# A change to a kernel

A Trainium2 kernel in raw Bass. Each change is traced through the code before it is run; then its result is given, and at the end why.

## The inputs

From the reference program:

~~~python
D_MODEL = 2048
BATCH = 1
SEQ = 256
DEPTH = 1
HEAD_DIM = 64
A_HEADS = 16
A_KV_HEADS = 4
A_WINDOW = 128
A_BLOCK = 128
B_HEADS = 8
B_BLOCK = 256
B_TOPK = 3
B_QCHUNK = 32
C_HEADS = 8
C_LATENT = 128
IDX_HEADS = 8
IDX_DIM = 32
C_TOPK_MAX = 256
C_QCHUNK = 128
REL_BUCKETS = 32
REL_MAX_DIST = 2048
N_ATTN_HEADS = A_HEADS + B_HEADS + C_HEADS
PEER_HEADS = 8
PEER_KEYS = 128
PEER_N = PEER_KEYS * PEER_KEYS
PEER_QDIM = 256
PEER_TOPK = 16
PEER_TCHUNK = 128
EPS = 1e-6
NEG = -1e30
IN_SPLITS = (A_HEADS * HEAD_DIM, A_KV_HEADS * HEAD_DIM, A_KV_HEADS * HEAD_DIM,
             B_HEADS * HEAD_DIM, B_HEADS * HEAD_DIM, B_HEADS * HEAD_DIM,
             C_HEADS * HEAD_DIM, C_LATENT, IDX_HEADS * IDX_DIM, IDX_DIM, IDX_HEADS,
             D_MODEL, D_MODEL, D_MODEL)
IN_COLS = sum(IN_SPLITS)
kernel_name = "hybrid_gated_swa_moba_dsa_peer"
_drawn_inputs = setup_inputs
def setup_inputs(seed: int = 0) -> dict:
    key = jax.random.key(seed)
    ks = jax.random.split(key, 18)
    def nrm(k, shape, scale):
        return jax.random.normal(k, shape, jnp.float32) * scale
    L = DEPTH
    return {
        "x": nrm(ks[0], (BATCH, SEQ, D_MODEL), 1.0),
        "rel_bias": nrm(ks[1], (REL_BUCKETS, N_ATTN_HEADS), 0.5),
        "g_mix": 1.0 + nrm(ks[2], (L, D_MODEL), 0.02),
        "w_in": nrm(ks[3], (L, D_MODEL, IN_COLS), D_MODEL ** -0.5),
        "a_sinks": nrm(ks[4], (L, A_HEADS), 0.5),
        "c_lat_gain": 1.0 + nrm(ks[5], (L, C_LATENT), 0.02),
        "c_w_uk": nrm(ks[6], (L, C_LATENT, C_HEADS, HEAD_DIM), C_LATENT ** -0.5),
        "c_w_uv": nrm(ks[7], (L, C_LATENT, C_HEADS, HEAD_DIM), C_LATENT ** -0.5),
        "w_br_a": nrm(ks[8], (L, A_HEADS * HEAD_DIM, D_MODEL), (A_HEADS * HEAD_DIM) ** -0.5),
        "w_br_b": nrm(ks[9], (L, B_HEADS * HEAD_DIM, D_MODEL), (B_HEADS * HEAD_DIM) ** -0.5),
        "w_br_c": nrm(ks[10], (L, C_HEADS * HEAD_DIM, D_MODEL), (C_HEADS * HEAD_DIM) ** -0.5),
        "w_out": nrm(ks[11], (L, D_MODEL, D_MODEL), D_MODEL ** -0.5),
        "g_ffn": 1.0 + nrm(ks[12], (L, D_MODEL), 0.02),
        "peer_w_q": nrm(ks[13], (L, D_MODEL, PEER_HEADS * PEER_QDIM), D_MODEL ** -0.5),
        "peer_sub_keys": nrm(ks[14], (L, PEER_HEADS, 2, PEER_KEYS, PEER_QDIM // 2), (PEER_QDIM // 2) ** -0.5),
        "peer_u": nrm(ks[15], (L, PEER_N, D_MODEL), D_MODEL ** -0.5),
        "peer_v": nrm(ks[16], (L, PEER_N, D_MODEL), 0.25),
        "g_final": 1.0 + nrm(ks[17], (D_MODEL,), 0.02),
    }
def setup_inputs(seed=0):
    import zlib
    import numpy as np
    out = dict(_drawn_inputs(seed))
    spreads = {}
    factors = {'a_sinks': 23.462, 'c_lat_gain': 5.347, 'g_ffn': 10.319, 'g_final': 7.969}
    for name, (base, spread) in spreads.items():
        noise = np.random.default_rng([zlib.crc32(name.encode()), seed]).standard_normal(out[name].shape)
        drawn = base * np.exp(spread * noise) if base else spread * noise
        out[name] = __import__('jax').numpy.asarray(drawn.astype(out[name].dtype))
    for name, factor in factors.items():
        out[name] = (out[name] * factor).astype(out[name].dtype)
    return out
~~~

## The kernel

This version passes the check below. Parts that the changes do not touch are left out, as marked.

~~~python
import math
from contextlib import ExitStack
import numpy as np
import concourse.bass as bass
from concourse import mybir
F32 = mybir.dt.float32
FR = mybir.dt.float32r
U32 = mybir.dt.uint32
ALU = mybir.AluOpType
ACT = mybir.ActivationFunctionType
AX = mybir.AxisListType
P = 128
T, D = 256, 2048
NT = T // P
NK = D // P
# ... lines 16 to 40 left out
NRAW, NHL = 4, 2
FIRST_COLS = [CL, IK, IQ, IQ + P, KA, KA + P, VA, VA + P] + [KB + P * j for j in range(4)] + [VB + P * j for j in range(4)]
N_FIRST = len(FIRST_COLS)
PAIRS = 16
# ... lines 45 to 47 left out
N_BR = N_FIRST + 4 * PAIRS
N_OUT = N_BR + NK
# ... lines 50 to 60 left out
WQ_TURN = tuple(WQ_AT[:u + 1].count(kib) for u, kib in enumerate(WQ_AT))
ACT_GROUP_AT = {at: n for n, at in enumerate([(8, k) for k in (3, 4, 6, 8, 10, 12, 14)] + [(9, k) for k in (0, 2, 4, 7, 9, 11, 14)]
                                             + [(10, k) for k in (0, 3, 5, 8, 11, 13)] + [(11, 1)])}
DVE_GROUP_AT = {at: n for n, at in enumerate([(9, k) for k in (1, 5, 9, 14)] + [(10, k) for k in (1, 5, 9, 14)] + [(11, k) for k in (1, 5, 9)])}
# ... lines 65 to 70 left out
N_EARLY = 12
N_LATE = NU - N_EARLY
# ... lines 73 to 90 left out
    return sum(1 for at in EARLY if at <= (u, k) and not on_pool(*at) and not on_pe(*at))
def pe_dots(u, k):
    return sum(1 for at in EARLY if at <= (u, k) and on_pe(*at))
def pool_dots(u, k):
    return sum(1 for at in EARLY if at <= (u, k) and on_pool(*at))
# ... lines 96 to 112 left out
FREED, SLOT = slot_order()
def pick_plan():
# ... lines 115 to 123 left out
    for u in range(N_EARLY):
        open_at = [k for k in range(PTOP) if (u > 0 or k > 2) and not on_pe(u, k) and not on_pool(u, k)]
        count = STEPS_BY_UNIT[u]
        for n, k in enumerate(open_at):
# ... lines 128 to 139 left out
def bucket_onehots():
# ... lines 141 to 146 left out
    for n, keep in enumerate([(d >= 0) & (d < A_WINDOW), d >= 0]):
        out[np.where(keep, bucket, BUCKETS), n, np.arange(384)] = 1.0
    return out
def build(nc, x, rel_bias, g_mix, w_in, a_sinks, c_lat_gain, c_w_uk, c_w_uv, w_br_a, w_br_b, w_br_c,
          w_out, g_ffn, peer_w_q, peer_sub_keys, peer_u, peer_v, g_final, out):
    ctx = ExitStack()
    K = 1024
    base = 16896
    def at(name, kib, shape, dt=F32):
# ... lines 156 to 163 stand in the diff
    raw_wide = raw[:, :, :, :].rearrange("p s (a b) c -> p s a (b c)", b=WIDE // P)
    gates = at("gates", 96, [P, PAIRS * 3 * T])
    yT = at("yT", 144, [P, NK * T])
    kT = at("kT", 160, [P, 12 * T])
    vals = at("vals", 172, [P, NT, V_COLS])
    q_st = at("q_st", 182, [P, 2, T])
    k_st = at("k_st", 184, [P, 2, T])
    bias_st = at("bias_st", 186, [P, 2, 2, T])
    cbias = at("cbias", 190, [P, 2, 3 * P])
    dsa_mask = at("dsa_mask", 193, [P, 3 * P])
    probs = at("probs", 194.5, [P, 2, 2, 3 * P])
    pT = at("pT", 200.5, [P, 2, 3 * P])
    o_st = at("o_st", 203.5, [P, NT, P])
    ident = at("ident", 204.5, [P, P])
    sinkb = at("sinkb", 207, [P, A_HEADS])
    stat = at("stat", 207.0625, [P, 7, 8])
    smax = at("smax", 207.3125, [P, 2, 2, NT, 2])
    rsum = at("rsum", 207.375, [P, 2, NT, 2])
    esink = at("esink", 207.40625, [P, 2, NT, 2])
    xin = at("xin", 96, [P, NT, D])
    junk0 = at("junk0", 112, [P, D])
    ikz = at("ikz", 120, [P, 4, T])
    iqT = at("iqT", 124, [P, 2, T])
    ikwT = at("ikwT", 126, [P, T])
    iw = at("iw", 127, [P, NT, IDX_HEADS])
# ... lines 189 to 201 left out
    mg_hi = at("mg_hi", 160, [P, NK * T], FR)
    mg_lo = at("mg_lo", 176, [P, NK * T], FR)
# ... lines 204 to 238 left out
    pre = [at(f"pre{i}", kib, [P, 4, GTOK, PKEYS]) for i, kib in enumerate((192, 152, 128))]
# ... lines 240 to 253 left out
    row_ring = [at(f"row_ring{i}", kib, [P, D]) for i, kib in enumerate(ROW_AT)]
    v_raw = [at(f"v_raw{i}", kib, [P, D]) for i, kib in enumerate(V_AT)]
    v_lo = [at(f"v_lo{i}", kib, [P, D], FR) for i, kib in enumerate(V_AT)]
    v_hi = [at(f"v_hi{i}", kib, [P, D], FR) for i, kib in enumerate(VH_AT)]
    c_hi = [at(f"c_hi{i}", kib, [P, NT, P], FR) for i, kib in enumerate((205, 202, 88, 89))]
    c_lo = [at(f"c_lo{i}", kib, [P, NT, P], FR) for i, kib in enumerate((206, 204, 90, 91))]
    x1f = [at(f"x1f{t}", kib, [P, D]) for t, kib in enumerate((72, 8))]
    gfin = at("gfin", 16, [P, D])
    outst = [at(f"outst{t}", kib, [P, D]) for t, kib in enumerate((128, 168))]
    ps = ctx.enter_context(nc.psum_tensor("ps", [P, 8, 512], F32))
    J, S_BANK, O_BANK, T_BANK, PT_BANK = 0, 2, 4, 5, 6
# ... lines 265 to 272 left out
    const_in = sem("const_in")
    sink_in = sem("sink_in")
    uk_in = sem("uk_in")
    raw_in = [sem(f"raw_in{i}") for i in range(NRAW)]
    wq_in = {kib: sem(f"wq{kib}_in") for kib in sorted(set(WQ_AT))}
    ident_ok = sem("ident_ok")
    pads_ok = sem("pads_ok")
    relx_ok = sem("relx_ok")
    hi_done = sem("hi_done")
    lo_done = sem("lo_done")
    blk_done = sem("blk_done")
    evac_done = sem("evac_done")
    SSQ = {0: 1, 1: 2, 2: 3, 4: 5, 5: 7}
    sq_ok = sem("sq_ok")
    ssq_ok = sem("ssq_ok")
    ve_ok = sem("ve_ok")
    rt_ok = sem("rt_ok")
    xn_ok = sem("xn_ok")
    pre_pe = sem("pre_pe")
    pre_ev = sem("pre_ev")
    bias_out = sem("bias_out")
    bias_sk = sem("bias_sk")
    xt_pe = sem("xt_pe")
    xt_hi = sem("xt_hi")
# ... lines 297 to 401 left out
    br_v = [(w[0].rearrange("(k p) c -> p k c", p=P), k0, k1)
            for w, k0, k1 in ((w_br_a, 0, 8), (w_br_b, 8, 12), (w_br_c, 12, 16))]
# ... lines 404 to 408 left out
    def span(start, size):
        return slice(start, start + size) if isinstance(start, int) else bass.ds(start, size)
    def wait(eng, s, value):
        if not isinstance(value, int) or value > 0:
            eng.wait_ge(s, value)
    def gate_on(eng, s, value, passed):
        if isinstance(value, int):
            return wait(eng, s, value)
# ... lines 417 to 422 left out
    def hi_slot(b):
        return b % NHL if b < PKEYS // 2 else b % RING
# ... lines 425 to 443 left out
    def landed(n0, j):
        if isinstance(n0, int):
            return W_INC * ((n0 + j) // NRAW + 1)
        return (W_INC // NRAW) * n0 + W_INC * (j // NRAW + 1)
    block = ctx.enter_context(nc.Block())
    @block.sync
    def _(sp):
# ... lines 451 to 455 left out
        for n, c in enumerate(FIRST_COLS):
            wait(sp, lo_done, n - NRAW + 1)
            sp.dma_start(raw[:, n % NRAW], w_in_v[:, :, c:c + P]).then_inc(raw_in[n % NRAW], W_INC)
        def body(kind, i, b):
# ... lines 460 to 462 left out
            for j, c in enumerate(cols):
                sp.wait_ge(lo_done, 8 * b + (N_FIRST + j - NRAW + 1))
                sp.dma_start(raw[:, j % NRAW], w_in_v[:, :, span(c, P)]).then_inc(raw_in[j % NRAW], W_INC)
        attention_bodies(sp, body)
        def branch(i):
            for j in range(NRAW):
                sp.wait_ge(lo_done, NRAW * i + (N_BR + j - NRAW + 1))
                for v, k0, k1 in br_v:
                    sp.dma_start(raw[:, j, k0:k1], v[:, :, span(P * NRAW * i + P * j, P)]).then_inc(raw_in[j], W_INC // 3)
        peeled(sp, NK // NRAW, branch)
        def project(i):
            for j in range(NRAW):
                sp.wait_ge(lo_done, NRAW * i + (N_OUT + j - NRAW + 1))
                sp.dma_start(raw_wide[:, j], w_out_v[:, NRAW * j:NRAW * (j + 1), span(WIDE * i, WIDE)]).then_inc(raw_in[j], W_INC)
# ... lines 477 to 479 left out
        sp.dma_start(gffn[:, :], g_ffn.to_broadcast([P, D])).then_inc(x1_in, 16)
# ... lines 481 to 494 left out
        for u in range(6, PH):
            sp.wait_ge(blk_done, N_WQ + 2 * (u - 6) + 2)
# ... lines 497 to 509 left out
        for n in range(RING, PKEYS):
# ... lines 511 to 516 left out
            if n == 3 * V_FEW + RING - 1:
                sp.dma_start(gfin[:, :], g_final.rearrange("(a d) -> a d", a=1).to_broadcast([P, D])).then_inc(fin_in, 16)
# ... lines 519 to 525 left out
    def _(pool):
# ... lines 527 to 532 left out
        def mask_bias(g):
            pool.wait_ge(b_in[g % 2], 16 * (g // 2 + 1))
            pool.wait_ge(s_read, g)
            m1 = dsa_mask[:, 0:T].unsqueeze(1).to_broadcast([P, 2, T])
            m0 = dsa_mask[:, T:3 * P].unsqueeze(1).to_broadcast([P, 2, P])
            nc.gpsimd.tensor_tensor(cbias[:, :, 0:T], bias_st[:, g % 2], m1, ALU.add).then_inc(cb_ok, 1)
            nc.gpsimd.tensor_tensor(cbias[:, :, T:3 * P], bias_st[:, g % 2, :, P:T], m0, ALU.add).then_inc(cb_ok, 1)
        pool.wait_ge(hi_done, 2)
        pool.wait_ge(lo_done, 1)
        for c in range(4):
            ks = slice(4 * c, 4 * c + 4)
            last = nc.gpsimd.tensor_tensor(w_lo[:, 1, ks], raw[:, 1, ks], w_hi[:, 1, ks].bitcast(F32), ALU.subtract)
# ... lines 545 to 564 left out
        def merge(i):
            for j in range(NRAW):
                m = NRAW * i + j
                wait(pool, m_lo, m - NRAW + 1)
                pool.wait_ge(m_mul, m + 1)
                nc.gpsimd.tensor_tensor(mtmp[:, j % 2, 0], mtmp[:, j % 2, 0], mtmp[:, j % 2, 1], ALU.add).then_inc(m_sum, 1)
                pool.wait_ge(m_sum, 2 * m + 1)
                nc.gpsimd.tensor_tensor(msum[:, j], mtmp[:, j % 2, 0], mtmp[:, j % 2, 2], ALU.add).then_inc(m_sum, 1)
# ... lines 573 to 586 left out
        def resolve(u):
            pool.wait_ge(cmp_ok, u)
            nc.gpsimd.tensor_tensor(pick[:, :, :, :], pick[:, :, :, :], ti_f[:, :, :].unsqueeze(2).to_broadcast([P, 2, PTOP, PTOP]), ALU.mult).then_inc(pk_pool, 1)
            for n, width in enumerate((8, 4, 2)):
                pool.wait_ge(pk_pool, 4 * (u - 1) + n + 1)
                nc.gpsimd.tensor_tensor(pick[:, :, :, 0:width], pick[:, :, :, 0:width], pick[:, :, :, width:2 * width], ALU.add).then_inc(pk_pool, 1)
            pool.wait_ge(pk_pool, 4 * u)
            nc.gpsimd.tensor_tensor(key_all[:, :, PTOP * u:PTOP * u + PTOP].unsqueeze(3), pick[:, :, :, 0:1], pick[:, :, :, 1:2], ALU.add).then_inc(res_ok, 1)
        work_done = 0
        for n, (u, k) in enumerate(EARLY):
# ... lines 597 to 612 left out
            if N_FEW <= n < N_FEW + RING:
                pool.wait_ge(blk_done, N_WQ + 8)
            elif u < 2:
                wait(pool, dot_ok, n - RING + 1)
# ... lines 617 to 640 left out
    def _(act):
        act.dma_start(xin[:, 1, :], x_v[:, 1, :]).then_inc(x_in[1], 16)
        act.dma_start(sinkb[:, :], a_sinks.to_broadcast([P, A_HEADS])).then_inc(sink_in, 16)
        act.dma_start(w_uk[:, :], c_w_uk[0].rearrange("c h d -> c (h d)")).then_inc(uk_in, 16)
        act.dma_start(w_uv[:, :], c_w_uv[0].rearrange("c h d -> c (h d)")).then_inc(uk_in, 16)
        def high(n0, j):
            wait(act, blk_done, n0 + (j - NHL + 1))
            act.wait_ge(raw_in[j % NRAW], landed(n0, j))
            nc.scalar.activation(w_hi[:, j % NHL], raw[:, j % NRAW], ACT.Copy).then_inc(hi_done, 1)
# ... lines 650 to 654 left out
        for t in range(NT):
            act.wait_ge(x_in[t], 16)
            wait(act, ssq_ok, t)
# ... lines 658 to 668 left out
        for k in range(NK):
# ... lines 670 to 672 left out
            nc.scalar.activation(act_hi[:, k], ps[:, 2 + k % 4, 0:T], ACT.Copy, scale=gains[:, k:k + 1]).then_inc(xt_hi, 1)
# ... lines 674 to 680 left out
                for t in range(NT):
                    i = nc.scalar.activation(junk0[:, P * t:P * t + P], clat[:, t], ACT.Square, accum_out=stat[:, 2, t:t + 1])
                i.then_inc(ssq_ok, 1)
                root(2, 2)
            else:
                c = P * (n - 6) if n < 8 else V_B + P * (n - 12)
                nc.scalar.activation(vals[:, :, c:c + P], rows, ACT.Copy).then_inc(turn_ev, 1)
        for n in range(N_FIRST):
            act.wait_ge(blk_done, n + 1)
            if n + 2 <= N_FIRST:
                high(0, n + 2)
            bank = ps[:, J + n % 2]
            if n in TURNED:
                r = TURNED.index(n)
                wait(act, turn_pe, r - 1)
                nc.scalar.activation(turn_st[:, r % 2], bank[:, 0:T], ACT.Copy).then_inc(evac_done, 1)
            elif n == 1:
                nc.scalar.activation(ikwT[:, :], bank[:, 0:T], ACT.Copy)
                for g in range(4):
                    i = nc.scalar.activation(ikz[32 * g:32 * g + 32, g], bank[0:IDX_DIM, 0:T], ACT.Copy)
                i.then_inc(evac_done, 1)
            elif n < 4:
                nc.scalar.activation(iqT[:, n - 2], bank[:, 0:T], ACT.Copy).then_inc(evac_done, 1)
            elif n < 6:
                for half in range(2):
                    kv = 2 * (n - 4) + half
                    for dst in range(2):
                        i = nc.scalar.activation(kT[64 * dst:64 * dst + 64, T * kv:T * kv + T],
                                                 bank[64 * half:64 * half + 64, 0:T], ACT.Copy)
                i.then_inc(evac_done, 1)
            else:
                c = T * (KT_B + n - 8)
                nc.scalar.activation(kT[:, c:c + T], bank[:, 0:T], ACT.Copy).then_inc(evac_done, 1)
# ... lines 714 to 727 left out
                    act.wait_ge(up_pe, 3 + t)
                    nc.scalar.activation(vals[:, t, V_C:V_COLS], ps[:, 4 + t, :], ACT.Copy).then_inc(up_ev, 1)
            if 5 <= n < 11:
                unit = n - 5
                act.wait_ge(lg_pe, unit + 1)
                wait(act, lg_use, unit - 1)
                nc.scalar.activation(relu_st[:, unit % 2], ps[:, S_BANK + unit % 2, :], ACT.Relu, scale=IDX_SCALE).then_inc(lg_ev, 1)
        turned(N_FIRST - 1)
        def body(kind, i, b):
            n0 = 8 * b + N_FIRST
            def gate(j):
                act.wait_ge(blk_done, n0 + (j + 1))
                nc.scalar.activation(gates[:, span(6 * T * b + T * (j - 2), T)], ps[:, J + j % 2, 0:T], ACT.Tanh,
                                     scale=0.5).then_inc(evac_done, 1)
            def queries(par):
                key = T * i if kind == "a" else 2 * T * i + T * ((KT_B if kind == "b" else KT_C) + par)
                gate_on(act, s_done, 2 * b + (par - 1), k_pass)
                nc.scalar.activation(k_st[:, par], kT[:, span(key, T)], ACT.Copy)
                act.wait_ge(blk_done, n0 + (par + 1))
                nc.scalar.activation(q_st[:, par], ps[:, J + par, 0:T], ACT.Copy).then_inc(evac_done, 1)
            def exps(par):
                act.wait_ge(nm_ok, 2 * b + (par + 1))
                for hh in range(2):
                    for t in range(NT):
                        cols = slice(T, 3 * P) if t == 0 else slice(0, T)
                        ins = nc.scalar.activation(probs[:, par, hh, cols], probs[:, par, hh, cols], ACT.Exp,
                                                   bias=smax[:, par, 1, t, hh:hh + 1], accum_out=rsum[:, par, t, hh:hh + 1])
                if kind == "a":
                    ins = nc.scalar.activation(esink[:, par], esink[:, par], ACT.Exp)
                ins.then_inc(e_done, 1)
            def probs_t(par):
                act.wait_ge(pt_done, 2 * b + (par + 1))
                wait(act, pv_done, 2 * b + par)
                nc.scalar.activation(pT[:, 0], ps[:, PT_BANK, 0:3 * P], ACT.Copy)
                nc.scalar.activation(pT[:, 1], ps[:, PT_BANK + 1, 0:3 * P], ACT.Copy).then_inc(pt_ev, 1)
            def outs_t(par):
                act.wait_ge(ot_done, 2 * b + (par + 1))
                nc.scalar.activation(yT[:, span(2 * T * b + T * par, T)], ps[:, T_BANK, 0:T], ACT.Copy).then_inc(y_ev, 1)
            def hi(j):
                high(n0, j)
# ... lines 768 to 790 left out
        act.wait_ge(blk_done, N_BR)
        act.wait_ge(y_ev, PAIRS)
        for c in range(4):
            nc.scalar.activation(act_hi[:, 4 * c:4 * c + 4], yT[:, 4 * T * c:4 * T * (c + 1)].rearrange("p (k t) -> p k t", t=T),
                                 ACT.Copy).then_inc(y_hi, 1)
        high(N_BR, 1)
        def merge(i):
            for j in range(NRAW):
                m = NRAW * i + j
                high(NRAW * i + N_BR, j + 2)
                act.wait_ge(m_sum, 2 * m + 2)
                nc.scalar.activation(mg_hi[:, span(T * m, T)], msum[:, j], ACT.Copy, scale=0.5).then_inc(m_hi, 1)
# ... lines 803 to 811 left out
        for c in range(NWIDE):
# ... lines 813 to 823 left out
            for t in range(NT):
                act.wait_ge(x1_ok, NT * c + t + 1)
                wait(act, sq_ok, 2 * c + t - 1)
# ... lines 827 to 829 left out
        def exps_of(u):
# ... lines 831 to 833 left out
            nc.scalar.activation(cw_all[:, span(PTOP * u, PTOP)], ts[:, :], ACT.Exp, bias=ntop[:, 0:1],
                                 accum_out=tsum[:, u:u + 1]).then_inc(ex_ok, 1)
        def scores_of(u):
            act.wait_ge(s2_ev, min(2 * u + 2, 2 * PH))
            wait(act, top_ok, u)
            nc.scalar.activation(sc_w[:, :, :], sc[:, span(2 * PKEYS * u, 2 * PKEYS)].rearrange("p (s k) -> p s k", s=2),
                                 ACT.Copy).then_inc(sw_ok, 1)
        def squared(u):
            act.wait_ge(dot_ok, dve_dots(u, PTOP) if u < N_EARLY else EARLY_DOTS + PTOP * (u - N_EARLY + 1))
            wait(act, sum_dot, pool_dots(u, PTOP) if u < N_EARLY else 0)
            wait(act, diag_ok, pe_dots(u, PTOP) if u < N_EARLY else 0)
            nc.scalar.activation(gel[:, 0], dots[u], ACT.Square, scale=2.0 * math.sqrt(0.044715)).then_inc(sqd_ok, 1)
        def tanh_of(u):
            act.wait_ge(arg_ok, u + 1)
            nc.scalar.activation(gel[:, 1], gel[:, 0], ACT.Tanh, scale=2.0 * math.sqrt(2.0 / math.pi)).then_inc(th_ok, 1)
        sc_by_tile = sc[:, :].rearrange("p (t r) -> p t r", t=NT)
        for w in range(2):
            act.wait_ge(hq_pe, w + 1)
            nc.scalar.activation(qp_st[:, w, 0:P], ps[:, J + w, 0:P], ACT.Copy).then_inc(hq_ev, 1)
# ... lines 853 to 863 left out
        for w in range(2 * PH):
            t0 = 1 if w < 2 else 0
            act.wait_ge(blk_done, N_WQ + w + 1)
            wait(act, s2_pe, w - 1)
            nc.scalar.activation(qp_st[:, w % 2, P * t0:T], ps[:, J + w % 2, P * t0:T], ACT.Copy).then_inc(qp_ev, 1)
# ... lines 869 to 897 left out
        def sum_of(u, k):
            act.wait_ge(prod_ok, pool_dots(u, k))
            slot = u_ring[:, SLOT[PTOP * u + k]]
            nc.scalar.activation(slot, slot, ACT.Copy, scale=0.5, accum_out=early_dots[:, u, k:k + 1]).then_inc(sum_dot, 1)
        def rows_turned(u, k):
            n = pe_dots(u, k) - 1
            for g in range(4):
                act.wait_ge(rt_pe, 4 * n + g + 1)
                if g == 0:
                    wait(act, mix_pe, n - 1)
# ... lines 908 to 941 left out
        def one_hots(G):
            wait(act, c_pe, G - 1)
# ... lines 944 to 994 left out
        def high_v(b):
# ... lines 996 to 998 left out
            wait(act, acc_ok, b - 1 if b < PKEYS // 2 + NHL else max(b - RING + 1, PKEYS // 2))
# ... lines 1000 to 1033 left out
    def _(dve):
        def mean_root(q, cols, count, summed=False):
# ... lines 1036 to 1038 left out
            nc.vector.tensor_scalar(s[:, 2:2 + cols], s[:, 0:cols], 1.0 / count, EPS, ALU.mult, ALU.add).then_inc(ve_ok, 1)
# ... lines 1040 to 1043 left out
            dve.drain()
            nc.vector.tensor_tensor(s[:, 4:4 + cols], s[:, 4:4 + cols], s[:, 2:2 + cols], ALU.mult)
            dve.drain()
            nc.vector.tensor_scalar(s[:, 4:4 + cols], s[:, 4:4 + cols], -0.5, 1.5, ALU.mult, ALU.add)
            dve.drain()
            last = nc.vector.tensor_tensor(s[:, 6:6 + cols], s[:, 6:6 + cols], s[:, 4:4 + cols], ALU.mult)
            if summed:
                last.then_inc(r_ok, 1)
            dve.drain()
        def low(n0, j):
            dve.wait_ge(hi_done, n0 + (j + 1))
            nc.vector.tensor_tensor(w_lo[:, j % NHL], raw[:, j % NRAW], w_hi[:, j % NHL].bitcast(F32), ALU.subtract).then_inc(lo_done, 1)
        nc.vector.memset(relx[BUCKETS:BUCKETS + 1, :], NEG).then_inc(relx_ok, 1)
        nc.vector.memset(ikz[:, :, :], 0.0).then_inc(pads_ok, 1)
        for t in range(NT):
            mean_root(t, 1, D)
            nc.vector.tensor_scalar(xin[:, t], xin[:, t], stat[:, t, 6:7], None, ALU.mult).then_inc(xn_ok, 1)
        low(0, 0)
        for k in range(NK):
            dve.wait_ge(xt_hi, k + 1)
            nc.vector.scalar_tensor_tensor(out=act_lo[:, k], in0=ps[:, 2 + k % 4, 0:T], scalar=gains[:, k:k + 1],
                                           in1=act_hi[:, k].bitcast(F32), op0=ALU.mult, op1=ALU.subtract).then_inc(xt_lo, 1)
        dve.wait_ge(lo_done, 2)
        def add_logits(unit):
# ... lines 1068 to 1070 left out
            for m, h in enumerate(heads):
# ... lines 1072 to 1074 left out
                else:
                    last = nc.vector.scalar_tensor_tensor(out=part, in0=src, scalar=iw[:, t, h:h + 1], in1=part, op0=ALU.mult, op1=ALU.add)
                if m == len(heads) - 1:
                    last.then_inc(lg_use, 1)
                dve.drain()
        def take8(t):
            part = score[:, 0:T] if t else score[:, T:3 * P]
            nc.vector.max(top8[:, :], part)
            dve.drain()
            nc.vector.match_replace(part, top8[:, :], part, TAKEN)
            dve.drain()
        rounds = [(t, r) for r in range(C_TOPK // 8) for t in range(NT)]
        per_block = {11: rounds[0:3], 12: rounds[3:6], 13: rounds[6:9], 14: rounds[9:12], 15: rounds[12:16]}
        for n in range(N_FIRST):
            if n + 2 <= N_FIRST:
                low(0, n + 2)
            if n == 1:
                mean_root(2, 2, LATENT)
                for t in range(NT):
                    nc.vector.tensor_scalar(clat[:, t], clat[:, t], stat[:, 2, 6 + t:7 + t], None, ALU.mult).then_inc(cn_ok, 1)
            if n == 5:
                dve.wait_ge(ct_ev, 2)
            if 5 <= n < 11:
                add_logits(n - 5)
            if n == 10:
                nc.vector.tensor_copy(top8[:, :], score[:, 0:8]).then_inc(score_ok, 1)
# ... lines 1101 to 1105 left out
        def body(kind, i, b):
            n0 = 8 * b + N_FIRST
            def softmax(par):
# ... lines 1109 to 1114 left out
                for hh in range(2):
                    for t in range(NT):
# ... lines 1117 to 1121 left out
                        last = nc.vector.tensor_tensor_reduce(out=probs[:, par, hh, cols], in0=ps[:, S_BANK + hh, cols], in1=bias,
                                                              scale=SCALE, scalar=TAKEN, op0=ALU.add, op1=ALU.max,
# ... lines 1124 to 1126 left out
                if kind == "a":
                    sinks = sinkb[:, span(4 * b + 2 * par, 2)]
# ... lines 1129 to 1132 left out
                if kind == "a":
                    dve.drain()
                    for t in range(NT):
                        last = nc.vector.tensor_tensor(esink[:, par, t], smax[:, par, 1, t], sinks, ALU.add)
                last.then_inc(nm_ok, 1)
            def outputs(par):
                dve.wait_ge(e_done, 2 * b + (par + 1))
                if kind == "a":
                    nc.vector.tensor_tensor(rsum[:, par], rsum[:, par], esink[:, par], ALU.add)
                    dve.drain()
                nc.vector.reciprocal(rsum[:, par], rsum[:, par])
                dve.drain()
                dve.wait_ge(pv_done, 2 * b + (par + 1))
                wait(dve, ot_done, 2 * b + par)
                nc.vector.tensor_tensor(o_st[:, :, :].rearrange("p t (h d) -> p t h d", h=2),
                                        ps[:, O_BANK, 0:2 * P].rearrange("p (t h d) -> p t h d", t=NT, h=2),
                                        rsum[:, par].unsqueeze(3).to_broadcast([P, NT, 2, HD]), ALU.mult).then_inc(o_done, 1)
            low(n0, 1)
            low(n0, 2)
            low(n0, 3)
            softmax(0)
            low(n0, 4)
            softmax(1)
            low(n0, 5)
            low(n0, 6)
            outputs(0)
            low(n0, 7)
            outputs(1)
            low(n0, 8)
        dve.wait_ge(sink_in, 16)
        attention_bodies(dve, body)
        for c in range(4):
            dve.wait_ge(y_hi, c + 1)
            nc.vector.tensor_tensor(act_lo[:, 4 * c:4 * c + 4], yT[:, 4 * T * c:4 * T * (c + 1)].rearrange("p (k t) -> p k t", t=T),
                                    act_hi[:, 4 * c:4 * c + 4].bitcast(F32), ALU.subtract).then_inc(y_lo, 1)
        low(N_BR, 1)
        def merge(i):
            for j in range(NRAW):
                m = NRAW * i + j
                dve.wait_ge(blk_done, m + (N_BR + 1))
                wait(dve, m_sum, 2 * m - 2)
                nc.vector.scalar_tensor_tensor(out=mtmp[:, j % 2, 0:2].rearrange("p g t -> p (g t)"), in0=gates[:, span(3 * T * m, 2 * T)],
                                               scalar=1.0, in1=ps[:, J + j % 2, :], op0=ALU.add, op1=ALU.mult)
                nc.vector.scalar_tensor_tensor(out=mtmp[:, j % 2, 2], in0=gates[:, span(3 * T * m + 2 * T, T)], scalar=1.0,
                                               in1=ps[:, S_BANK + j % 2, 0:T], op0=ALU.add, op1=ALU.mult).then_inc(m_mul, 1)
                low(NRAW * i + N_BR, j + 2)
                dve.wait_ge(m_hi, m + 1)
                nc.vector.scalar_tensor_tensor(out=mg_lo[:, span(T * m, T)], in0=msum[:, j], scalar=0.5,
                                               in1=mg_hi[:, span(T * m, T)].bitcast(F32), op0=ALU.mult, op1=ALU.subtract).then_inc(m_lo, 1)
        peeled(dve, NK // NRAW, merge)
        for c in range(NWIDE):
# ... lines 1184 to 1186 left out
            dve.wait_ge(blk_done, NRAW * (c + 1) + N_OUT)
# ... lines 1188 to 1192 left out
            if not last_one:
                cols = x1[:, :, WIDE * c:WIDE * (c + 1)]
                nc.vector.tensor_tensor(cols, cols, ps[:, 2 * (c % 2):2 * (c % 2) + 2, :], ALU.add).then_inc(x1_ok, NT)
# ... lines 1196 to 1199 left out
            else:
                for t in range(NT):
                    cols = x1[:, t, WIDE * c:WIDE * (c + 1)]
                    nc.vector.tensor_tensor(cols, cols, ps[:, 2 * (c % 2) + t, :], ALU.add).then_inc(x1_ok, 1)
# ... lines 1204 to 1206 left out
        for t in range(NT):
            nc.vector.tensor_reduce(stat[:, 3, t:t + 1], part[:, t, :], AX.X, ALU.add)
# ... lines 1209 to 1213 left out
        iota_pick = iota_f[:, 0:PTOP].unsqueeze(1).unsqueeze(1).to_broadcast([P, 2, PTOP, PTOP])
        def pick_step(u, step):
# ... lines 1216 to 1232 left out
            elif step == 3:
                for s in range(2):
                    nc.vector.max_index(ti[:, s, 8:16], tv[:, s, 8:16], sc_r[:, s])
                wait(dve, ex_ok, u)
                nc.vector.tensor_tensor(cand[:, :, :], tv[:, 0].unsqueeze(2).to_broadcast([P, PTOP, PTOP]),
                                        tv[:, 1].unsqueeze(1).to_broadcast([P, PTOP, PTOP]), ALU.add)
# ... lines 1239 to 1252 left out
            elif step == 9:
                last = nc.vector.tensor_tensor(pick[:, :, :, :], thl[:, :, :].unsqueeze(3).to_broadcast([P, 2, PTOP, PTOP]), iota_pick,
# ... lines 1255 to 1257 left out
            elif step == 10:
                nc.vector.tensor_tensor(pick[:, :, :, :], pick[:, :, :, :], ti[:, :, :].unsqueeze(2).to_broadcast([P, 2, PTOP, PTOP]),
                                        ALU.mult)
            elif step == 11:
                nc.vector.tensor_reduce(key_all[:, :, span(PTOP * u, PTOP)], pick[:, :, :, :], AX.X, ALU.add)
            elif step == 12:
                wait(dve, res_ok, u)
                nc.vector.scalar_tensor_tensor(out=idx_all[:, span(PTOP * u, PTOP)], in0=key_all[:, 0, span(PTOP * u, PTOP)],
                                               scalar=float(PKEYS), in1=key_all[:, 1, span(PTOP * u, PTOP)],
                                               op0=ALU.mult, op1=ALU.add).then_inc(idx_ok, 1)
        def dot(u, k):
            slot = SLOT[PTOP * u + k]
            dve.wait_ge(u_in[slot], u_count(PTOP * u + k))
            nc.vector.tensor_tensor_reduce(out=u_ring[:, slot], in0=u_ring[:, slot], in1=h2p[u // PH], scale=0.5, scalar=0.0,
                                           op0=ALU.mult, op1=ALU.add, accum_out=dots[u][:, k:k + 1]).then_inc(dot_ok, 1)
        def diagonal(u, k):
            n = pe_dots(u, k) - 1
            dve.wait_ge(mix_pe, n + 1)
            nc.vector.tensor_tensor_reduce(out=diag_st[:, n % 2], in0=ident_r[:, :], in1=ps[:, 2 + n % 2, 0:P], scale=0.5, scalar=0.0,
                                           op0=ALU.mult, op1=ALU.add, accum_out=early_dots[:, u, k:k + 1]).then_inc(diag_ok, 1)
        def gelu_argument(u):
            par = u % 2
            dve.wait_ge(sqd_ok, u + 1)
            nc.vector.scalar_tensor_tensor(out=gel[:, 0], in0=gel[:, 0], scalar=1.0, in1=dots[u],
                                           op0=ALU.add, op1=ALU.mult).then_inc(arg_ok, 1)
        def coefficients(u):
# ... lines 1284 to 1287 left out
            nc.vector.scalar_tensor_tensor(out=coef[:, par], in0=gel[:, 1], scalar=1.0, in1=dots[u], op0=ALU.add, op1=ALU.mult)
            dve.drain()
            w = cw_all[:, span(PTOP * u, PTOP)]
# ... lines 1291 to 1297 left out
        def unweighted(rows, picks, tok):
            nc.vector.tensor_tensor(rows, iota_f[:, :].unsqueeze(1).to_broadcast([P, GTOK, P]),
                                    picks[:, 1, tok:tok + GTOK].unsqueeze(2).to_broadcast([P, GTOK, P]), ALU.is_equal)
# ... lines 1301 to 1303 left out
        for step in range(PICK_STEPS):
            pick_step(0, step)
        for c, k in EARLY:
            if k == 0 and c % PH == 0:
                dve.wait_ge(hp_ok, c // PH + 1)
            if (c, k) == (2, 0):
                dve.wait_ge(blk_done, N_WQ + 12)
# ... lines 1311 to 1323 left out
            if (c, k) in DVE_GROUP_AT:
                j = DVE_GROUP_AT[c, k]
                dve.wait_ge(pk_ev, 1)
                wait(dve, dc_pe, j - 1)
# ... lines 1328 to 1348 left out
        def late_op(n):
            slot, unit, k = row_slot(n), N_EARLY + n // PTOP % N_LATE, n % PTOP
            dve.wait_ge(row_in[slot], 16 * row_count(n))
            if n < LATE_OPS:
                nc.vector.tensor_tensor_reduce(out=row_ring[slot][:, :], in0=row_ring[slot][:, :], in1=xg[:, 1], scale=0.5, scalar=0.0,
                                               op0=ALU.mult, op1=ALU.add, accum_out=dots[unit][:, k:k + 1]).then_inc(dot_ok, 1)
# ... lines 1355 to 1358 left out
            nc.vector.scalar_tensor_tensor(out=x1f[1][:, :], in0=row_ring[slot][:, :], scalar=cw_all[:, PTOP * unit + k:PTOP * unit + k + 1],
                                           in1=x1f[1][:, :], op0=ALU.mult, op1=ALU.add).then_inc(row_ok, 1)
# ... lines 1361 to 1376 left out
        def add_half(t, h):
            cols = slice(D // 2 * h, D // 2 * (h + 1))
            dve.wait_ge(fin_pe, 2 * t + h + 1)
            nc.vector.tensor_tensor(x1f[t][:, cols], x1f[t][:, cols], ps[:, 4 * t + 2 * h:4 * t + 2 * h + 2, :].rearrange("p a b -> p (a b)"),
                                    ALU.add).then_inc(sum_ok, 1)
        def mean_square(t):
            s = stat[:, 4 + t]
            dve.wait_ge(ssq_ok, SSQ[4 + t])
            nc.vector.tensor_scalar(s[:, 3:4], s[:, 0:1], s[:, 1:2], 1.0 / D, ALU.add, ALU.mult)
            dve.drain()
            nc.vector.tensor_scalar(s[:, 2:3], s[:, 3:4], EPS, None, ALU.add).then_inc(ve_ok, 1)
        def inverse_root(t):
# ... lines 1389 to 1394 left out
            nc.vector.tensor_scalar(s[:, 4:5], s[:, 4:5], -0.5, 1.5, ALU.mult, ALU.add)
# ... lines 1396 to 1409 left out
        mean_square(1)
        out_half(0, 1)
        inverse_root(1)
        out_half(1, 0)
        out_half(1, 1)
    @block.tensor
    def _(pe):
        PRODUCTS = ((0, 0), (0, 1), (1, 0))
# ... lines 1418 to 1429 stand in the diff
        nc.tensor.transpose(ps[:, 6, 0:NK + 1], gain_rows[0:NK + 1, :], ident[0:NK + 1, 0:NK + 1]).then_inc(pre_pe, 1)
        pe.wait_ge(relx_ok, 1)
        nc.tensor.matmul(ps[0:16, 7, 0:384], relx[:, 0:16], onehot[:, 0], start=True, stop=True).then_inc(pre_pe, 1)
        nc.tensor.matmul(ps[0:16, 1, 0:384], relx[:, 16:32], onehot[:, 1], start=True, stop=True).then_inc(pre_pe, 1)
        pe.wait_ge(xn_ok, NT)
        def first_part(k):
            pe.wait_ge(xt_lo, k + 1)
            for m, (wp, ap) in enumerate(PRODUCTS):
                last = nc.tensor.matmul(ps[:, J, 0:T], w_parts[wp][:, 0, k], act_parts[ap][:, k], start=(k == 0 and m == 0), stop=(k == NK - 1 and m == 2))
            return last
        for k in range(NK):
            wait(pe, xt_lo, k - 3)
            for t in range(NT):
                last = nc.tensor.transpose(ps[:, 2 + k % 4, P * t:P * t + P], xin[:, t, P * k:P * k + P], ident[:, :])
            last.then_inc(xt_pe, 1)
            if k == 4:
                pe.wait_ge(lo_done, 1)
            if k >= 4:
                first_part(k - 4)
        for k in range(NK - 4, NK):
            last = first_part(k)
        last.then_inc(blk_done, 1)
        pe.wait_ge(pre_ev, 3)
        def logits(unit):
            pe.wait_ge(evac_done, 4)
            wait(pe, lg_ev, unit - 1)
            t, heads, width = (0, range(4 * unit, 4 * unit + 4), P) if unit < 2 else (1, range(2 * unit - 4, 2 * unit - 2), T)
            for m, h in enumerate(heads):
# ... lines 1458 to 1460 left out
        def turn(n):
            r = TURNED.index(n)
            pe.wait_ge(evac_done, n + 1)
            wait(pe, turn_ev, r - 1)
            if r == 1:
                pe.wait_ge(up_ev, 4)
            for t in range(NT):
                last = nc.tensor.transpose(ps[:, PT_BANK + r % 2, P * t:P * t + P], turn_st[:, r % 2, P * t:P * t + P], ident[:, :])
            last.then_inc(turn_pe, 1)
        for n in range(N_FIRST):
            pe.wait_ge(lo_done, n + 1)
            wait(pe, evac_done, n - 1)
            bank, slot = ps[:, J + n % 2], n % NHL
            if n:
                by_column(bank[:, 0:T], slot, 0, NK).then_inc(blk_done, 1)
            if n - 1 in TURNED:
                turn(n - 1)
            if n == 3:
                pe.wait_ge(cn_ok, NT)
                for t in range(NT):
                    last = nc.tensor.transpose(ps[:, T_BANK, P * t:P * t + P], clat[:, t], ident[:, :])
                last.then_inc(ct_pe, 1)
                for t in range(NT):
                    last = nc.tensor.transpose(ps[:, O_BANK, P * t:P * t + P], ikwT[:, P * t:P * t + P], ident[:, :])
                last.then_inc(ct_pe, 1)
            if n == 4:
# ... lines 1487 to 1495 left out
            if 5 <= n < 11:
                if n == 5:
                    pe.wait_ge(pads_ok, 1)
                logits(n - 5)
        turn(N_FIRST - 1)
        pe.wait_ge(lg_ev, 6)
        pe.wait_ge(turn_ev, len(TURNED))
        def body(kind, i, b):
            n0 = 8 * b + N_FIRST
            def weights(j):
                pe.wait_ge(lo_done, n0 + (j + 1))
                pe.wait_ge(evac_done, n0 + (j - 1))
                by_column(ps[:, J + j % 2, 0:T], j % NHL, 0, NK).then_inc(blk_done, 1)
            def scores(par):
                pe.wait_ge(evac_done, n0 + (par + 1))
                wait(pe, s_read, 2 * b + par)
                for t in (1, 0):
                    for hh in range(2):
                        rows = slice(HD * hh, HD * hh + HD)
                        keys = k_st[rows, par, 0:T if t else P]
                        last = nc.tensor.matmul(ps[:, S_BANK + hh, 0:T] if t else ps[:, S_BANK + hh, T:3 * P], q_st[rows, par, P * t:P * t + P], keys,
                                                start=True, stop=True)
                last.then_inc(s_done, 1)
            def turn_probs(par):
                pe.wait_ge(e_done, 2 * b + (par + 1))
                wait(pe, pt_ev, 2 * b + par)
# ... lines 1522 to 1525 left out
            def values(par):
                pe.wait_ge(pt_ev, 2 * b + (par + 1))
                wait(pe, o_done, 2 * b + par)
                for hh in range(2):
                    col = HD * i if kind == "a" else 2 * P * i + ((V_B if kind == "b" else V_C) + P * par + HD * hh)
                    nc.tensor.matmul(ps[:, O_BANK, HD * hh:HD * hh + HD], pT[:, hh, T:3 * P], vals[:, 0, span(col, HD)], start=True, stop=True)
                    for s in range(NT):
                        last = nc.tensor.matmul(ps[:, O_BANK, P + HD * hh:P + HD * hh + HD], pT[:, hh, P * s:P * s + P],
                                                vals[:, s, span(col, HD)], start=(s == 0), stop=(s == NT - 1))
                last.then_inc(pv_done, 1)
            def turn_outs(par):
                pe.wait_ge(o_done, 2 * b + (par + 1))
                wait(pe, y_ev, 2 * b + par)
# ... lines 1539 to 1558 left out
        pe.wait_ge(evac_done, N_BR)
        def merge(i):
            for j in range(NRAW):
                pe.wait_ge(lo_done, NRAW * i + (N_BR + j + 1))
                wait(pe, m_mul, NRAW * i + (j - 1))
                waits = None
                if isinstance(i, int) and j == 0:
                    waits = lambda k: pe.wait_ge(y_lo, k // 4 + 1)
                by_column(ps[:, J + j % 2, 0:T], j % NHL, 0, 8, waits)
                by_column(ps[:, J + j % 2, T:2 * T], j % NHL, 8, 12, waits)
                by_column(ps[:, S_BANK + j % 2, 0:T], j % NHL, 12, NK, waits).then_inc(blk_done, 1)
# ... lines 1570 to 1581 left out
        def query_part(w, cols, k0, k1):
            for k in range(k0, k1):
                last = nc.tensor.matmul(ps[:, J + w % 2, cols], wq[WQ_AT[w // 2]][:, k, P * (w % 2):P * (w % 2) + P], xgT[:, k, cols],
                                        start=(k == 0), stop=(k == NK - 1))
            return last
        for c in range(NWIDE):
            wait(pe, x1_ok, NT * (c - 1))
            for j in range(NRAW):
# ... lines 1590 to 1592 left out
                for t in range(NT):
                    for kk in range(NRAW):
                        k = NRAW * j + kk
                        for m, (wp, ap) in enumerate(PRODUCTS):
                            last = nc.tensor.matmul(ps[:, 2 * (c % 2) + t, :], mg_parts[ap][:, T * k + P * t:T * k + P * t + P],
                                                    w_wide[wp][:, j % NHL, kk], start=(k == 0 and m == 0), stop=(k == NK - 1 and m == 2))
                last.then_inc(blk_done, 1)
# ... lines 1600 to 1629 left out
        for j in range(2):
            query_part(j, slice(P, T), 0, NK).then_inc(blk_done, 1)
# ... lines 1632 to 1635 left out
        for w in range(2, 2 * PH):
            pe.wait_ge(wq_in[WQ_AT[w // 2]], 16 * WQ_TURN[w // 2])
            pe.wait_ge(qp_ev, w - 1)
            query_part(w, slice(0, T), 0, NK).then_inc(blk_done, 1)
# ... lines 1640 to 1647 left out
        def pe_dot(u, k):
            n, slot = pe_dots(u, k) - 1, SLOT[PTOP * u + k]
            pe.wait_ge(u_in[slot], u_count(PTOP * u + k))
            for g in range(4):
                wait(pe, rt_ev, 4 * n + g - 1)
                for m in range(4):
                    last = nc.tensor.transpose(ps[:, g % 2, P * m:P * m + P], u_ring[:, slot, P * (4 * g + m):P * (4 * g + m) + P], ident[:, :])
                last.then_inc(rt_pe, 1)
            wait(pe, diag_ok, n - 1)
# ... lines 1657 to 1664 left out
        def turn_picks(tile):
# ... lines 1666 to 1670 left out
            else:
                for m, src in enumerate((key_all[:, 0, 0:PICKS], key_all[:, 1, 0:PICKS], cw_all[:, 0:PICKS])):
# ... lines 1673 to 1681 left out
        def matrices(G):
            pe.wait_ge(oh_ok, G + 1)
            wait(pe, c_ev, G - 1)
# ... lines 1685 to 1687 left out
        def dve_matrices(j):
            pe.wait_ge(od_ok, j + 1)
            wait(pe, dc_ev, j - 1)
# ... lines 1691 to 1720 left out
        def add_block(i, v_slots, first=False, final=False):
            for j in range(RING):
                if not (first and j == 0):
                    pe.wait_ge(vl_ok, RING * i + (j + 1))
                for t in range(NT):
# ... lines 1726 to 1731 left out
                    for c in range(4):
                        for m, (vp, cp) in enumerate(PRODUCTS):
# ... lines 1734 to 1740 left out
        add_block(0, (NHL, RING), first=True)
        with pe.Fori(1, PKEYS // RING // 2) as i:
            add_block(i, (NHL, RING))
# ... lines 1744 to 1763 left out
~~~

## The check

Each version is built for the chip and then run in the instruction-level simulator with its race detector on. The run must end, and the outputs must be finite and agree with the reference within bounds. A version can fail by a data race, a semaphore race, a deadlock, NaN or inf, wrong values, a read of memory that it has not written, or a refusal by the build. The simulator fills memory that was never written with NaN and refuses most reads of bytes that still belong to an earlier tile.

## Change 1, to the kernel above

~~~diff
--- before.py
+++ after.py
@@ -156,8 +156,8 @@
         return nc.alloc_sbuf_tensor_at(name, shape, dt, offset=base + int(kib * K))
     def sem(name):
         return ctx.enter_context(nc.semaphore(name))
-    act_hi = at("act_hi", 0, [P, NK, T], FR)
-    act_lo = at("act_lo", 16, [P, NK, T], FR)
+    act_both = at("act_both", 0, [P, 2, NK, T], FR)
+    act_hi, act_lo = act_both[:, 0], act_both[:, 1]
     w_hi = at("w_hi", 32, [P, NHL, NK, P], FR)
     w_lo = at("w_lo", 48, [P, NHL, NK, P], FR)
     raw = at("raw", 64, [P, NRAW, NK, P])
@@ -1418,12 +1418,16 @@
         w_parts, act_parts, mg_parts = (w_hi, w_lo), (act_hi, act_lo), (mg_hi, mg_lo)
         w_wide = [w[:, :, :, :].rearrange("p s (a b) c -> p s a (b c)", b=WIDE // P) for w in w_parts]
         def by_column(out_ap, slot, k0, k1, waits=None):
+            twice = out_ap.unsqueeze(1).to_broadcast([P, 2, T])
             for k in range(k0, k1):
                 if waits is not None:
                     waits(k)
-                for m, (wp, ap) in enumerate(PRODUCTS):
-                    last = nc.tensor.matmul(out_ap, w_parts[wp][:, slot, k], act_parts[ap][:, k],
-                                            start=(k == k0 and m == 0), stop=(k == k1 - 1 and m == 2))
+                if k == k0:
+                    nc.tensor.matmul(out_ap, w_hi[:, slot, k], act_hi[:, k], start=True, stop=False)
+                    nc.tensor.matmul(out_ap, w_hi[:, slot, k], act_lo[:, k], start=False, stop=False)
+                else:
+                    nc.tensor.matmul(twice, w_hi[:, slot, k], act_both[:, :, k], start=False, stop=False)
+                last = nc.tensor.matmul(out_ap, w_lo[:, slot, k], act_hi[:, k], start=False, stop=(k == k1 - 1))
             return last
         pe.wait_ge(ident_ok, 2)
         pe.wait_ge(const_in, 16 * 4)
~~~

### Trace

1. Hunk 1 replaces `act_hi` (0 KiB) and `act_lo` (16 KiB) by one tensor `act_both` `[P, 2, NK, T]` at 0 KiB, with the old names as views. Hunk 2 changes `by_column` on TensorE. It adds `twice`, a zero-step view `[P, 2, T]` of the PSUM output. The first k keeps its three matmuls. Each later k issues one matmul of `w_hi` against both activation parts, then one of `w_lo` against `act_hi`. The banks touched are J, J+1, S_BANK and S_BANK+1. No wait or increment line changes.

2. Layout. One part is 16 * 256 * 4 = 16384 bytes per partition, so `act_both` takes 32768 bytes and ends at 32 KiB, where `w_hi` starts. `act_both[:, 0]` starts at 0 and `act_both[:, 1]` at 16384 bytes, exactly the old addresses. The new tensor overlaps nothing that the old pair did not.

3. Do the old uses survive the change from tensor to view? `act_hi[:, k]` becomes `[P, T]`. `act_hi[:, 4 * c:4 * c + 4].bitcast(F32)` is a `[P, 4, T]` slice with a same-width cast, of the kind that `w_hi[:, 1, ks].bitcast(F32)` already uses. `first_part` reads `act_parts[ap][:, k]`, still two dims. Uses in left-out lines cannot be checked.

4. Moving operand. `act_both[:, :, k]` is `[P, 2, T]`, its dim of 2 stepping 4096 elements along the partition and its dim of 256 stepping 1. Partitions come from dim 0 only, and 4096 fits a 16-bit step. It streams 512 columns, exactly the limit the Trainium skill gives under TensorE: Matmul & The Clock Gate. Its dtype is FR, like the stationary `w_hi[:, slot, k]`, so the pair remains consistent.

5. Output operand. For block n = 1, `out_ap` is `bank[:, 0:T]` on bank 1, 1024 bytes. `unsqueeze(1)` gives `[P, 1, T]` and the broadcast `[P, 2, T]` with step 0 on the middle dim. The free shapes (2, 256) agree on both sides. For merge, `ps[:, J + j % 2, T:2 * T]` covers bytes 1024 to 2047 of one bank. No output crosses a bank.

6. Does naming each output element twice lose an addition? Take n = 1, k = 1. Streamed columns 0 to 255 carry `w_hi.T @ act_hi`, columns 256 to 511 carry `w_hi.T @ act_lo`, both aimed at columns 0 to 255 of bank 1. The Trainium skill's PSUM — Partial Sum Buffer page says that with the first-matmul flag clear, an element whose written bit is set accumulates the current output element into PSUM. The TensorE page streams one column per cycle, so two visits to the same element lie 256 columns apart. Taken literally, both products are added. The rule that names repeated destinations as lossy concerns a DMA, whose writes have no ordering; it does not govern this accumulator. The skill does not describe a matmul output with a zero step, so a simulator that evaluates the whole instruction before one write would keep only the last visit. That is the open risk.

7. Are the bits set before the first doubled write? At k = k0 the plain matmul with `start=True` writes all 256 columns and sets their bits; the next two have `start=False` and add. With k0 = 0, the doubled matmul at k = 1 therefore meets set bits. For k0 = 8 it first occurs at k = 9, for k0 = 12 at k = 13. Had the doubled form carried `start=True`, its overwrite semantics would have been in question; the `if k == k0` branch keeps it out.

8. Does a start in the second half of a merge bank harm the first? The order is 0 to 8 into columns 0:256, then 8 to 12 into 256:512. The first group has finished all its adds before `start=True` at k = 8 clears bits; only bits are cleared, never data. The groups are not interleaved.

9. Product set and order. Old order per k: hi*hi, hi weight by lo activation, lo weight by hi activation. New order per element: first half of the stream, second half, then `w_lo` with `act_hi`. At k = 5 this is the same sequence of three additions. At k = 15, `stop=(k == k1 - 1)` lands on the `w_lo` matmul; for merge it lands at k = 7, 11 and 15. No range has length 1, so the first and last k never coincide.

10. Readiness of both halves. In the first projection, block 0 goes through `first_part`, whose `pe.wait_ge(xt_lo, k + 1)` reaches 16 before block 1, and every `act_lo[:, k]` is written from `act_hi[:, k]`. Blocks from n = 1 on therefore read finished bytes. In merge with i = 0 and j = 0, `pe.wait_ge(y_lo, k // 4 + 1)` runs before the matmuls of each k. For k = 1 it is 1, covering k slices 0 to 3 of both parts, since VectorE waits on `y_hi` at c + 1 first. For k = 4 it becomes 2, for k = 15 it becomes 4.

11. Could the doubled read touch a slice still being written at that time? At k = 3 it reads 1024 bytes at 3072 and 1024 bytes at 19456. ScalarE may be writing `act_hi` slices 4 to 7 from byte 4096, VectorE `act_lo` slices 4 to 7 from byte 20480. The bytes are disjoint, although they lie inside the span between the two runs.

12. Reuse and completion. `by_column` returns the final `w_lo` matmul, and `.then_inc(blk_done, 1)` sits on it. Matmuls complete in program order, so `blk_done` still covers the doubled ones, and the readers of J and of the weight slots stay protected. The counts of `blk_done`, `lo_done` and `evac_done` do not move, which leaves the loop formulas such as `n0 + (j + 1)` valid.

13. Weighing. Addresses, shapes, waits, flags and product order all close. The riskiest new access is the zero-step PSUM output `twice`; the line that supports it is the plain `start=True` matmul at k0, after which each streamed element adds where its bit is set. If repeated visits were collapsed, the hi*hi term would vanish for 15 of 16 k and the values would be far off; if the view were disallowed, the build would refuse. Neither is shown by a printed rule, so the forecast is a pass with real doubt, wrong values being the main alternative.

Verdict before the run: it passes the check (chance of passing: 56 in 100).

### Result

The version was refused by the build.

~~~text
AssertionError: Matmult output 0 (ps): the access pattern [[4096, 128], [0, 2], [1, 256]] ([step, count] pairs, steps in elements) names some elements more than once. No semaphore wait can go between two writes of one instruction, and bass does not define which of them stays (an accumulating DMA loses additions). Name each element once, or split the instruction into several, each waiting for the one before to complete.
  line 1765, in kernel: build(nc, *args)
  line 1415, in build: @block.tensor
  line 1479, in _: by_column(bank[:, 0:T], slot, 0, NK).then_inc(blk_done, 1)
  line 1429, in by_column: nc.tensor.matmul(twice, w_hi[:, slot, k], act_both[:, :, k], start=False, stop=False)
~~~

## Why change 1 failed

Another version passed the same check. Against the failing version (the hunks that bear on the fault; 7 others are left out):

~~~diff
--- before.py
+++ after.py
@@ -1053,6 +1056,10 @@
         def low(n0, j):
             dve.wait_ge(hi_done, n0 + (j + 1))
             nc.vector.tensor_tensor(w_lo[:, j % NHL], raw[:, j % NRAW], w_hi[:, j % NHL].bitcast(F32), ALU.subtract).then_inc(lo_done, 1)
+        def join(n0, j):
+            dve.wait_ge(blk_done, n0 + (j + 1))
+            wait(dve, evac_done, n0 + (j - 1))
+            nc.vector.tensor_reduce(joined[:, j % 2], ps[:, J + j % 2].rearrange("p (h t) -> p t h", h=2), AX.X, ALU.add).then_inc(join_ok, 1)
         nc.vector.memset(relx[BUCKETS:BUCKETS + 1, :], NEG).then_inc(relx_ok, 1)
         nc.vector.memset(ikz[:, :, :], 0.0).then_inc(pads_ok, 1)
         for t in range(NT):
@@ -1418,16 +1436,26 @@
         w_parts, act_parts, mg_parts = (w_hi, w_lo), (act_hi, act_lo), (mg_hi, mg_lo)
         w_wide = [w[:, :, :, :].rearrange("p s (a b) c -> p s a (b c)", b=WIDE // P) for w in w_parts]
         def by_column(out_ap, slot, k0, k1, waits=None):
-            twice = out_ap.unsqueeze(1).to_broadcast([P, 2, T])
             for k in range(k0, k1):
                 if waits is not None:
                     waits(k)
-                if k == k0:
-                    nc.tensor.matmul(out_ap, w_hi[:, slot, k], act_hi[:, k], start=True, stop=False)
-                    nc.tensor.matmul(out_ap, w_hi[:, slot, k], act_lo[:, k], start=False, stop=False)
-                else:
-                    nc.tensor.matmul(twice, w_hi[:, slot, k], act_both[:, :, k], start=False, stop=False)
-                last = nc.tensor.matmul(out_ap, w_lo[:, slot, k], act_hi[:, k], start=False, stop=(k == k1 - 1))
+                for m, (wp, ap) in enumerate(PRODUCTS):
+                    last = nc.tensor.matmul(out_ap, w_parts[wp][:, slot, k], act_parts[ap][:, k],
+                                            start=(k == k0 and m == 0), stop=(k == k1 - 1 and m == 2))
+            return last
+        def wide_part(bank, slot, k):
+            both, low_part = (w_hi[:, slot, k], act_both[:, :, k]), (w_lo[:, slot, k], act_hi[:, k])
+            pair = bank.rearrange("p (h t) -> p h t", h=2)
+            if k == 0:
+                nc.tensor.matmul(pair, *both, start=True, stop=False)
+                last = nc.tensor.matmul(bank[:, 0:T], *low_part, start=False, stop=False)
+            else:
+                nc.tensor.matmul(bank[:, 0:T], *low_part, start=False, stop=False)
+                last = nc.tensor.matmul(pair, *both, start=False, stop=(k == NK - 1))
+            return last
+        def by_pairs(bank, slot):
+            for k in range(NK):
+                last = wide_part(bank, slot, k)
             return last
         pe.wait_ge(ident_ok, 2)
         pe.wait_ge(const_in, 16 * 4)
@@ -1473,10 +1499,10 @@
             last.then_inc(turn_pe, 1)
         for n in range(N_FIRST):
             pe.wait_ge(lo_done, n + 1)
-            wait(pe, evac_done, n - 1)
+            wait(pe, join_ok, n - 1)
             bank, slot = ps[:, J + n % 2], n % NHL
             if n:
-                by_column(bank[:, 0:T], slot, 0, NK).then_inc(blk_done, 1)
+                by_pairs(bank, slot).then_inc(blk_done, 1)
             if n - 1 in TURNED:
                 turn(n - 1)
             if n == 3:
@@ -1508,8 +1534,8 @@
             n0 = 8 * b + N_FIRST
             def weights(j):
                 pe.wait_ge(lo_done, n0 + (j + 1))
-                pe.wait_ge(evac_done, n0 + (j - 1))
-                by_column(ps[:, J + j % 2, 0:T], j % NHL, 0, NK).then_inc(blk_done, 1)
+                pe.wait_ge(join_ok, n0 + (j - 1))
+                by_pairs(ps[:, J + j % 2], j % NHL).then_inc(blk_done, 1)
             def scores(par):
                 pe.wait_ge(evac_done, n0 + (par + 1))
                 wait(pe, s_read, 2 * b + par)
~~~

`twice = out_ap.unsqueeze(1).to_broadcast([P, 2, T])` gives the middle dimension step 0 and count 2. It becomes the output of `nc.tensor.matmul(twice, w_hi[:, slot, k], act_both[:, :, k], ...)`.

The refused pattern is `[[4096, 128], [0, 2], [1, 256]]`. The 4096 is one row of `ps`, 8 × 512 elements. The output names 2 × 256 = 512 places, but only 256 are distinct. The build fails at the call `by_column(bank[:, 0:T], slot, 0, NK)`, first made at n = 1. At k = 0 the plain branch runs, so k = 1 is the first doubled matmul.

The rule comes from the message: an instruction's output must name each element once. The DMA page states it for a DMA destination.

The repair cures it. In `wide_part`, `pair` is `bank.rearrange("p (h t) -> p h t", h=2)`, which names columns 0 to 255 and 256 to 511 once each. `join` then adds the halves with `tensor_reduce` into `joined`, and `weights` and the loop over n wait on `join_ok` before reusing a bank. The merge keeps `by_column`, restored to three matmuls with a plain output. The kernel before the change also used only plain outputs there.

On a chip. The build refuses this version, so no program exists and nothing reaches a chip.

The trace in hindsight. Step 6 went wrong. It found the zero-step output and then set the repeated-destination rule aside: "it does not govern this accumulator". It took per-element accumulation in PSUM as permission for one instruction to visit an element twice. The page describes adding to an element whose bit is set.

Step 5 checked that shapes (2, 256) agree and that no bank is crossed, but not that the 512 named places are distinct. The `to_broadcast` line alone shows they are not. Step 13 did name a refusal, but ranked it behind a pass and wrong values.

Two small slips. In step 11, `act_lo` slices 4 to 7 begin at byte 20480, exactly where the second run ends, so they lie after the span, not inside it. In step 13, "15 of 16 k" holds for the projections only; in the merge it would be 7 of 8, 3 of 4 and 3 of 4.

To carry over. When a matmul's output is made with `to_broadcast` or a zero step, multiply its counts and compare with the distinct elements it names. Accumulation in PSUM does not make a repeated output element acceptable to this build.
